# A change to a kernel

A Trainium2 kernel in raw Bass. Each change is traced through the code before it is run; then its result is given, and at the end why.

## The inputs

From the reference program:

~~~python
D_MODEL = 1024
BATCH = 1
SEQ = 512
DEPTH = 1
DEC_BATCH = 8
DEC_SEQ = 1
PAST_LEN = 2048
PAGE_SIZE = 128
H_A = 4
DK_A = 128
DV_A = 128
W_QK_A = H_A * DK_A
W_V_A = H_A * DV_A
C_CONV = 2 * W_QK_A + W_V_A
CONV_W = 4
CHUNK = 64
H_B = 8
HD_B = 64
W_B = H_B * HD_B
MOBA_BLOCK = 256
MOBA_TOPK = 3
Q_BLOCK = 64
ROPE_THETA = 500000.0
ROT_DIM = HD_B // 4
D_FF = 4 * D_MODEL
EPS = 1e-6
SPLIT_SIZES = (C_CONV, W_V_A, H_A, H_A, W_B, W_B, W_B, D_MODEL, D_MODEL)
N_IN = C_CONV + W_V_A + 2 * H_A + 3 * W_B + 2 * D_MODEL
F32 = jnp.float32
kernel_name = 'hybrid_gated_delta_moba_step'
_drawn_inputs = setup_inputs
def setup_inputs(seed: int = 0) -> dict:
    key = jax.random.key(seed)
    keys = jax.random.split(key, 20)
    n_pages = PAST_LEN // PAGE_SIZE
    n_pool = (DEC_BATCH * n_pages * 5) // 4
    def normal(k, shape, scale):
        return jax.random.normal(k, shape, F32) * scale
    def gain(k, shape):
        return 1.0 + normal(k, shape, 0.02)
    perm = jax.random.permutation(keys[4], n_pool)
    page_table = perm[:DEC_BATCH * n_pages].reshape(DEC_BATCH, n_pages).astype(jnp.int32)
    dt = jnp.exp(jax.random.uniform(keys[9], (DEPTH, H_A), F32, math.log(1e-3), math.log(1e-1)))
    return {
        'x_prompt': normal(keys[0], (BATCH, SEQ, D_MODEL), 1.0),
        'x_sample': normal(keys[1], (DEC_BATCH, DEC_SEQ, D_MODEL), 1.0),
        'cache_k': normal(keys[2], (DEPTH, n_pool, PAGE_SIZE, H_B, HD_B), 1.0),
        'cache_v': normal(keys[3], (DEPTH, n_pool, PAGE_SIZE, H_B, HD_B), 1.0),
        'page_table': page_table,
        'state_delta': normal(keys[5], (DEPTH, DEC_BATCH, H_A, DK_A, DV_A), 0.05),
        'state_conv': normal(keys[6], (DEPTH, DEC_BATCH, CONV_W - 1, C_CONV), 1.0),
        'norm1_w': gain(keys[7], (DEPTH, D_MODEL)),
        'w_in': normal(keys[8], (DEPTH, D_MODEL, N_IN), D_MODEL ** -0.5),
        'conv_w': normal(keys[10], (DEPTH, CONV_W, C_CONV), CONV_W ** -0.5),
        'a_log': jnp.log(jax.random.uniform(keys[11], (DEPTH, H_A), F32, 1.0, 16.0)),
        'dt_bias': dt + jnp.log(-jnp.expm1(-dt)),
        'delta_norm_w': gain(keys[12], (DEPTH, DV_A)),
        'w_proj_a': normal(keys[13], (DEPTH, W_V_A, D_MODEL), W_V_A ** -0.5),
        'w_proj_b': normal(keys[14], (DEPTH, W_B, D_MODEL), W_B ** -0.5),
        'w_out': normal(keys[15], (DEPTH, D_MODEL, D_MODEL), D_MODEL ** -0.5),
        'norm2_w': gain(keys[16], (DEPTH, D_MODEL)),
        'w_up': normal(keys[17], (DEPTH, D_MODEL, D_FF), D_MODEL ** -0.5),
        'w_down': normal(keys[18], (DEPTH, D_FF, D_MODEL), D_FF ** -0.5),
        'norm_f_w': gain(keys[19], (D_MODEL,)),
    }
def setup_inputs(seed=0):
    import zlib
    import numpy as np
    out = dict(_drawn_inputs(seed))
    spreads = {}
    factors = {'delta_norm_w': 65.478,
     'norm2_w': 9.353,
     'norm_f_w': 23.397,
     'cache_k': 4.447,
     'cache_v': 4.073}
    for name, (base, spread) in spreads.items():
        noise = np.random.default_rng([zlib.crc32(name.encode()), seed]).standard_normal(out[name].shape)
        drawn = base * np.exp(spread * noise) if base else spread * noise
        out[name] = jnp.asarray(drawn.astype(out[name].dtype))
    for name, factor in factors.items():
        out[name] = (out[name] * factor).astype(out[name].dtype)
    return out
~~~

## The kernel

This version passes the check below. Parts that the changes do not touch are left out, as marked.

~~~python
from contextlib import ExitStack
import numpy as np
import concourse.bass as bass
from concourse import mybir
ALU = mybir.AluOpType
ACT = mybir.ActivationFunctionType
AX = mybir.AxisListType
F32 = mybir.dt.float32
F32R = mybir.dt.float32r
I32 = mybir.dt.int32
U8 = mybir.dt.uint8
P = 128
# ... lines 13 to 15 left out
NT = SEQ + NS
KT = DM // P
# ... lines 18 to 43 left out
U_GATE = N1
U_MERGE = U_GATE + 16
U_OUT = U_MERGE + 8
U_MLP = U_OUT + 8
NU = U_MLP + 64
K_ID, K_ONE, K_TRI, K_PAST, K_LT8, K_ROPE = 0, 128, 256, 384, 896, 960
K_PAGE = K_ROPE + 5 * ROT
K_PICK = K_PAGE + HB
K_N = K_PICK + 4
LEVELS = 7
TILES = (4, 0, 1, 2, 3)
SPLIT_ORDER = (0, 2, 1, 3, 4, 6, 5, 7)
STAGES = (["sums", "decays", "turn", "products", "start"]
          + [f"{part}{lv}" for lv in range(1, LEVELS) for part in ("left", "right")]
          + ["inverse_k", "new_v", "new_state", "normalise", "turn_out", "keep_out"])
LAG = 4
def delta_order():
    slots = [[(stage, c) for c in range(p, NCH, 2) for stage in STAGES] for p in range(2)]
    n = len(slots[0])
    order = []
    for i in range(n + LAG):
        if i < n:
            order.append(slots[0][i])
        if i >= LAG:
            order.append(slots[1][i - LAG])
    return order
GROUPS = NS * NPAGE // 2
ROUNDS = GROUPS // 2
U_C, U_Z, U_TURN = 13, 25, 7
S_ROWS = 98
NC12, NWOVEN = U_Z - U_C, N1 - U_C
def keys_in_unit(u):
    return 2 if 7 <= u < 12 else 0
# ... lines 77 to 89 stand in the diff
                     ("sm_oms", 13), ("sel_turn", 15), ("sel_red", 16), ("sel2_turn", 17), ("select", 18), ("bias", 20),
# ... lines 91 to 97 stand in the diff
        fill[6 + half].append(("sm_rows", half))
# ... lines 99 to 106 stand in the diff
            if r == 15:
                fill[at + 2].append(("turn_values", 0))
    return fill
R_N1, R_N2, R_CW, R_DN, R_NF, R_N = 0, 8, 16, 64, 65, 73
def constants():
    i = np.arange(P)
    c = np.zeros((P, K_N), np.float32)
    c[:, K_ID:K_ID + P] = np.eye(P)
    c[:, K_ONE:K_ONE + P] = 1.0
    c[:, K_TRI:K_TRI + P] = i[:, None] <= i[None, :]
    c[:, K_PAST + SEQ - P:K_PAST + SEQ] = np.where(i[None, :] <= i[:, None], 0.0, -BIG)
    n = np.arange(8)
    c[:, K_LT8:K_LT8 + 64] = (n[None, :] < n[:, None]).reshape(1, 64)
    inv = np.exp(np.arange(HALF, dtype=np.float32) * np.float32(-2.0 * np.log(500000.0) / ROT))
    pos = np.full((5, P), PAST, np.float32)
    pos[:4] = np.arange(SEQ).reshape(4, P)
    ang = pos.T[:, :, None] * inv
    c[:, K_ROPE:K_PAGE] = np.concatenate([np.cos(ang), np.sin(ang)], -1).reshape(P, 5 * ROT)
    c[:, K_PAGE:K_PICK] = (i // 4 % HB)[:, None] == np.arange(HB)[None, :]
    c[:, K_PICK:] = ((i % 4) ^ (i // 32))[:, None] == np.arange(4)[None, :]
    m = np.zeros((P, LEVELS - 1, P), np.float32)
    for lv in range(LEVELS - 1):
        s = 1 << lv
        low = ((i[:, None] // s) % 2 == 1) & (i[None, :] // s == i[:, None] // s - 1)
        m[:, lv] = low.T if lv else low
    return c, m.reshape(P, (LEVELS - 1) * P)
class Link:
    def __init__(self, eng, sem):
        self.eng, self.sem, self.n = eng, sem, 0
# ... lines 136 to 139 left out
def hybrid_step(nc, const_f, const_m, x_prompt, x_sample, cache_k, cache_v, page_table, state_delta, state_conv,
# ... lines 141 to 148 left out
    with ExitStack() as ctx:
        pos = [16512]
        def at(name, shape, dt=F32, offset=None):
            size = int(np.prod(shape[1:])) * (1 if dt == U8 else 4)
            if offset is None:
                offset = pos[0]
                pos[0] += (size + 31) // 32 * 32
            return nc.alloc_sbuf_tensor_at(name, shape, dt, offset=offset)
# ... lines 157 to 166 left out
        gate_a = at("gate_a", [P, 8, NT], F32, ht_at)
# ... lines 168 to 234 left out
        xn = at("xn", [P, 2, NT], F32, r2 + 16640 + 4096)
        r1 = pos[0]
        ring = at("ring", [P, 4, 2, WB], F32, r1)
        lg = at("lg", [P, NS, HB, NPAGE], F32, r1 + 16384)
        mtv = at("mtv", [P, 4, WB], F32, r1 + 20480)
        cmf = at("cmf", [P, LEVELS - 1, P], F32, r1 + 20480)
        sq_ = [at("sqb0", [P, HA, DA], F32, r1 + 20480), at("sqb1", [P, HA, DA], F32, r1 + 26624)]
        st = at("st", [P, 2, HA, DA], F32, r1 + 22528)
        tm = at("tm", [P, NCH, CC], F32, r1 + 28672)
        xin = at("xin", [P, 5, DM], F32, r1 + 28672)
        wr = at("wr", [R_N, P], F32, r1 + 28672 + 20480)
        yn = at("yn", [P, 5, DM], F32, r1 + 28672 + 20480 + 512)
        state = at("state", [P, NS * HA, DA], F32, r2)
        dbc = at("dbc", [P, DA, NS * HA], F32, r2 + 16640)
        zs = at("zs", [P, 4, NT], F32, r1 + 53248)
        mts = at("mts", [NS, 3 * WB], F32, r1 + 53248)
        mq = at("mq", [P, 2, NT], F32, r1 + 77952)
        scr = at("scr", [3 * NS, CC], F32, r1 + 70144)
        rtmp = at("rtmp", [P, 2, SEQ], F32, r1 + 28672)
        otmp = at("otmp", [NS, WB], F32, r1 + 32768)
        qt = at("qt", [P, 4, SEQ], F32, r1 + 61568)
        kt = at("kt", [P, 4, SEQ], F32, r1 + 69760)
        d0 = r1 + 61568
        qgt = at("qgt", [P, 2, HA, P], F32, d0)
        Dm = at("Dm", [P, 2, HA, P], F32, d0 + 4096)
        Em = at("Em", [P, 2, HA, P], F32, d0 + 8192)
        An = at("An", [P, 2, HA, P], F32, d0 + 12288)
        qkt = at("qkt", [P, 2, HA, P], F32, d0 + 16384)
        sts = at("sts", [P, 4, HA, DA], F32, ht_at + 4 * NT * 4)
        sts6 = at("sts6", [P, HA, DA], F32, rb_at)
# ... lines 265 to 270 stand in the diff
        sgb = at("sgb", [P, NT], F32, r1 + 55328)
        mx_ = at("mx_", [P, NT], F32, r1 + 57408)
        sqh = at("sqh", [P, 2, NT], F32, r1 + 33280)
        ssum = at("ssum", [P, NT], F32, r1 + 37440)
        rel = at("rel", [P, 2, NT], F32, r1 + 39520)
        uu = at("uu", [P, 2, NT], F32, r1 + 43680)
        ys = at("ys", [NS, DM], F32, r1 + 61568)
        assert r1 + 82208 <= 229376, r1 + 82208
        ps = ctx.enter_context(nc.psum_tensor("ps", [P, 8 * 512], F32))
        def bank(b, n=512, rows=P):
            return ps[0:rows, b * 512:b * 512 + n]
        def unit_ps(b):
            return ps[:, b * 1024 + 256:b * 1024 + 256 + NT]
        ident, ones = cf[:, K_ID:K_ID + P], cf[:, K_ONE:K_ONE + P]
        def sem(name):
            return ctx.enter_context(nc.semaphore(name))
        def bc(ap, shape):
            return ap.broadcast_to(shape)
        (c_landed, x_landed0, x_landed1, x_landed2, x_landed3, x_landed4, pt_landed, st_landed, stored, stored_kv,
         stored_cs, ht_kept, ht_landed, id_landed, wr_landed, qb_kept, qb_landed, qb_rest) = [sem(n) for n in (
            "c_landed", "x_landed0", "x_landed1", "x_landed2", "x_landed3", "x_landed4", "pt_landed", "st_landed",
            "stored", "stored_kv", "stored_cs", "ht_kept", "ht_landed", "id_landed", "wr_landed", "qb_kept", "qb_landed", "qb_rest")]
        x_landed = [x_landed0, x_landed1, x_landed2, x_landed3, x_landed4]
        w_landed = [sem(f"w_landed{i}") for i in range(4)]
        kv_landed = [sem(f"kv_landed{i}") for i in range(4)]
        a_own, v_own, g_own = sem("a_own"), sem("v_own"), sem("g_own")
        w_split_hi, w_split_lo, unit_done = sem("w_split_hi"), sem("w_split_lo"), sem("unit_done")
        unit_out = sem("unit_out")
        names = """x_squares eps_set x_roots y_ready y_turned ht_turned ht_out xn_ready xh_out xl_out mq_turned mt_out mts_out vn_out rope_k
            k_prod k_red tap_out conv_out th_out silu_out tm_turned tm_out qk_turned qk_out att_sums att_max att_exp pt_turned
# ... lines 301 to 304 left out
            on_ready on_turned on_gated ona_h_out ona_l_out bd_out sd_out gate_out mix_ready
            mh_out ml_out h_out sq2_out ssum_ready hx_h hx_l rel_out relsq_out uu_ready uh_out ul_out yt_turned
            hw_out h_half sq_half sum_half yf_sums yf_root yf_inv ys_done y_act y_dve v_scaled vb_masked vb_turned att_norm att_turned""".split()
        S = {n: sem(n) for n in names}
# ... lines 309 to 318 left out
        once_at = {name: (engine, i) for engine, steps in once.items() for i, name in enumerate(steps)}
# ... lines 320 to 328 left out
        def w_source(u):
# ... lines 330 to 334 left out
            if u < U_MERGE:
                branch, j = divmod(u - U_GATE, 8)
# ... lines 337 to 343 left out
        def load_unit(eng, u):
            if u >= 4:
                eng.wait_ge(S_lo, u - 3)
            for half, src in enumerate(w_source(u)):
# ... lines 348 to 353 left out
                act.wait_ge(unit_done, base + (u - 1))
            act.activation(w_high[:, u % 2], w_raw[:, s], ACT.Copy).then_inc(S_hi, 1)
        def split_low(dve, u, base=0):
            dve.wait_ge(S_hi, base + (u + 1))
            dve.tensor_tensor(w_low[:, u % 2], w_raw[:, u % 4], w_high[:, u % 2].bitcast(F32),
                              ALU.subtract).then_inc(S_lo, 1)
        def product(pe, u, out, rhs_h, rhs_l, ks=range(KT), before_k=None, first=0, whole=None):
            n, last = whole or len(ks), None
            for i, k in enumerate(ks):
                if before_k is not None:
                    before_k(i)
                for w, x in ((w_high, rhs_h), (w_high, rhs_l), (w_low, rhs_h)):
                    for a, b in ((0, 256), (256, NT)):
                        last = pe.matmul(out[:, a:b], w[:, u % 2, k, :], x[:, i, a:b],
                                         start=(first + i == 0 and w is w_high and x is rhs_h),
                                         stop=(first + i == n - 1 and w is w_low), skip_group_check=True)
            return last
        def out_ps(j):
            return unit_ps((U_OUT + j) % 2 + (2 if j < 2 else 0))
        def score_bank(n, cols=512):
            return bank(4 + n % 2, cols)
        turn_bank, rows_bank = bank(6), bank(7)
        def woven_ps(m):
            return unit_ps((U_C + m) % 2)
        def turned_half(k, half):
            first = 2048 * (1 - half) + 256 * k
            return ps[:, first:first + 256]
        def token_half(ap, half):
            return ap[:, 256 * half:256 * half + 256]
# ... lines 383 to 389 stand in the diff
            return b + 1 + b // 4
        block = ctx.enter_context(nc.Block())
        @block.sync
        def _(sp):
            sp.dma_start(cf[:, 0:P], const_f[:, 0:P]).then_inc(id_landed, 16)
            sp.dma_start(xin[0:NS, 4, :], xs).then_inc(x_landed[4], 16)
            for t in range(4):
                sp.dma_start(xin[:, t, :], xp[t * P:(t + 1) * P, :]).then_inc(x_landed[t], 16)
            load_unit(sp, 0)
            load_unit(sp, 1)
            sp.dma_start(cf[:, P:], const_f[:, P:]).then_inc(c_landed, 16)
            sp.dma_start(cmf[:], const_m.rearrange("p (l c) -> p l c", l=LEVELS - 1)).then_inc(c_landed, 16)
            sp.dma_start(alog[:], bc(a_log, [P, HA])).then_inc(c_landed, 16)
            sp.dma_start(dtb[:], bc(dt_bias, [P, HA])).then_inc(c_landed, 16)
            sp.dma_start(scr[:], state_conv[0].rearrange("b i c -> (b i) c")).then_inc(c_landed, 16)
            load_unit(sp, 2)
            load_unit(sp, 3)
            sp.dma_start(pt[:], page_table.rearrange("b n -> (b n)").rearrange("(o n) -> o n", o=1)).then_inc(pt_landed, 16)
            sp.dma_start(sc_sample[0, :, 0:2, :], state_conv[0, :, 1:3, :]).then_inc(stored, 16)
            sp.wait_ge(pt_landed, 16)
            npool = cache_k.shape[1]
            def keep_queries():
                sp.wait_ge(*done("rope_q"))
                sp.dma_start(qb_dram, mts[:, 0:WB]).then_inc(qb_kept, 16)
                sp.wait_ge(qb_kept, 16)
                for first, last, landed in ((0, 1, qb_landed), (1, NS, qb_rest)):
                    sp.dma_start(qb[:, first:last].rearrange("p b c -> p (b c)"),
                                 bc(qb_dram[first:last].rearrange("(o b) c -> o (b c)", o=1), [P, (last - first) * WB]))\
                        .then_inc(landed, 16)
# ... lines 419 to 443 left out
            for n in range(NA):
                if n and n % 2 == 0 and U_C + 5 + n // 2 < U_GATE + 4:
# ... lines 446 to 509 left out
            for i, (t, half) in enumerate(((3, 0), (3, 512), (1, 0), (1, 512))):
# ... lines 511 to 520 left out
        def _(g):
# ... lines 522 to 593 left out
            behind[KEYS_BEFORE] = U_GATE + 2
# ... lines 595 to 656 left out
        def _(act):
# ... lines 658 to 666 left out
            for i, t in enumerate(TILES):
                n = P if t < 4 else NS
                act.wait_ge(x_landed[t], 16)
                A(junk[0:n, :], xin[0:n, t, :], ACT.Square, scale=DM ** -0.5, accum_out=ss[0:n, t:t + 1])\
# ... lines 671 to 677 left out
            for half in range(2):
                act.wait_ge(S["y_turned"], 3 + 2 * half)
                for i, k in enumerate(SPLIT_ORDER):
                    act.wait_ge(S["xl_out"], KT * half + max(i, 1))
                    A(token_half(xh[:, k], half), turned_half(k, half), ACT.Copy,
                      scale=fw[:, R_N1 + k:R_N1 + k + 1]).then_inc(S["xh_out"], 1)
# ... lines 684 to 702 left out
            m_of = {u: (j if kind == "q" else 4 + j if kind == "k" else 8 + j)
                    for u, (kind, j, _) in enumerate(UNITS1) if kind in "qkv"}
            def head_out(n):
                act.wait_ge(S["qk_turned"], n + 1)
                A((qt if n < 4 else kt)[:, n % 4], bank(7), ACT.Copy, scale=ATT_SCALE if n < 4 else 1.0)\
                    .then_inc(S["qk_out"], 1)
            for u, (kind, j, _) in enumerate(UNITS1[:U_C]):
# ... lines 710 to 729 left out
                else:
                    A(baf[:], unit_ps(u % 2)[0:8, :], ACT.Copy).then_inc(unit_out, 1)
# ... lines 732 to 734 left out
                if u == 7:
                    act.wait_ge(*done("ba_out"))
                    A(beta[:], ba[:, :, 0:HA], ACT.Tanh, scale=0.5).then_inc(*did("sig_out"))
                    link(A(alog[:], alog[:], ACT.Exp))
                    act.wait_ge(*done("sp_in"))
                    link(A(gt[:], gt[:], ACT.Exp, scale=-1.0))
# ... lines 741 to 747 left out
            def conv_taps(m):
# ... lines 749 to 751 left out
                A(cvr[:, m % 2], woven_ps(m)[:, 0:SEQ], ACT.Copy, scale=fw[:, R_CW + 36 + m:R_CW + 37 + m])\
                    .then_inc(S["tap_out"], 1)
                A(tail[:, m], woven_ps(m)[:, SEQ - 3:NT], ACT.Copy).then_inc(unit_out, 1)
            def conv_tanh(m):
                act.wait_ge(S["conv_out"], m + 1)
                act.wait_ge(unit_out, U_C + m + 1)
                A(woven_ps(m)[:, 0:SEQ], cvr[:, m % 2], ACT.Tanh).then_inc(S["th_out"], 1)
            def z_tanh(m):
                act.wait_ge(unit_done, U_C + m + 1)
                A(zs[:, m - NC12], woven_ps(m), ACT.Tanh, scale=0.5).then_inc(unit_out, 1)
# ... lines 762 to 767 left out
            def exp_scores(n):
# ... lines 769 to 774 left out
                A(prob[:, n % 2, 0:N], score_bank(n, N), ACT.Exp, scale=-1.0, bias=nbias[:, n % 3:n % 3 + 1],
# ... lines 776 to 785 left out
            for n in range(NA):
# ... lines 787 to 810 left out
                if n == 26:
                    act.wait_ge(S["bd_out"], 1)
                    A(xp4[:, :, :, 0], cvs[:], ACT.Tanh).then_inc(*did("sm_tanh"))
# ... lines 814 to 821 left out
                        act.wait_ge(S["tm_out"], 8)
                    A(sqc[:].rearrange("p a d -> p (a d)"), tm[:, c, 0:2 * HA * DA], ACT.Square).then_inc(S["sq_out"], 1)
                if n == 3:
                    act.wait_ge(S["mt_out"], 12)
                    act.wait_ge(S["mts_out"], 12)
                    act.dma_start(v_prompt[0, 0].rearrange("(t p) h d -> p t (h d)", p=P), mtv[:])\
                        .then_inc(stored_kv, 16)
                    act.dma_start(v_sample[0].rearrange("b s h d -> (b s) (h d)"), mts[:, 2 * WB:])\
                        .then_inc(stored_kv, 16)
                if h == TURN_AT and q_t >= 1:
                    attention_high(q_t - 1)
            act.wait_ge(*done("sm_sums"))
            A(bank(4, 64), bank(4, 64), ACT.Sqrt, bias=eps[:])
            act.wait_ge(S["sq_red"], NCH)
            A(qks[:], qks[:], ACT.Sqrt, bias=eps[:]).then_inc(*did("ssr_out"))
            A(ss[:, 0:1], eps[:], ACT.Tanh)
            act.wait_ge(S["k_scaled"], 1)
            for i, scaled in ((0, "q_scaled"), (1, "k_scaled")):
                for h in range(HA):
                    part = tm[:, 1, i * 512 + h * DA:i * 512 + (h + 1) * DA]
                    last = A(part, part, ACT.Copy, scale=qks[:, 1, HA * i + h:HA * i + h + 1])
                last.then_inc(S[scaled], 1)
            act.wait_ge(S["pt_turned"], NA)
            act.wait_ge(S["att_pv"], NA)
            act.wait_ge(S["tm_turned"], NC12)
            def gate(n):
                u = U_GATE + n
                if n < 12:
                    load_unit(act, u + 4)
# ... lines 851 to 857 stand in the diff
            def by_head(ap):
                return ap.rearrange("p (h c) -> p h c", h=HA)
            def decays(c):
                p, X = c % 2, by_head(slot_banks(c % 2)[0])
                act.wait_ge(S["gb_sums"], c + 1)
                if c >= 2:
                    act.wait_ge(S["ona_l_out"], c - 1)
                A(glx[:, c, 0:HA], X[:, :, P - 1], ACT.Exp).then_inc(S["dec_in"], 1)
                for h in range(HA):
                    last = A(An[:, p, h], X[:, h], ACT.Abs, scale=-1.0, bias=gc[:, c, h:h + 1])
                last.then_inc(S["dec_in"], 1)
                act.wait_ge(S["dec_in"], 2 * c + 2)
                A(An[:, p], An[:, p], ACT.Exp, scale=-1.0).then_inc(S["dec_n"], 1)
                act.wait_ge(S["dec_n"], c + 1)
                A(glx[:, c, HA:], An[:, p, :, P - 1], ACT.Copy).then_inc(S["gl_out"], 1)
                if c < 2:
                    act.wait_ge(S["q_scaled"], c + 1)
                    for h in range(HA):
                        last = A(sq_[p][:, h], tm[:, c, h * DA:(h + 1) * DA], ACT.Copy, scale=egc[:, c, h:h + 1])
                    last.then_inc(S["qg_scaled"], 1)
            filled = delta_fill()
            for i, (stage, c) in enumerate(delta_order()):
                p, rep = c % 2, c // 2
                lv = int(stage[-1]) if stage[-1].isdigit() else 0
                n_lv = (LEVELS - 1) * rep + lv
                X, Y = (by_head(b) for b in slot_banks(p))
                if stage == "decays":
                    if c != 2:
                        decays(c)
# ... lines 887 to 925 left out
                elif stage == "keep_out":
# ... lines 927 to 930 left out
                    if c == 0:
                        A(ss[:, 0:1], eps[:], ACT.Tanh)
                for what, k in filled[i]:
                    if what == "gate" and k % 4 == 3:
                        gate(k // 4)
                    elif what == "sm_rows":
                        act.wait_ge(*done(f"sm_kv{k}"))
                        act.wait_ge(S["k_prod"], 40)
                        A(srow[:, k], bank(6 + k, 512, S_ROWS), ACT.Copy).then_inc(*did(f"sm_rows{k}"))
                    elif what == "sm_osq":
                        act.wait_ge(*done("sm_dlt"))
                        A(sn[:], so[:], ACT.Square).then_inc(*did("sm_osq"))
                    elif what == "sm_oroot":
                        act.wait_ge(*done("sm_oms"))
                        A(sn[:], sn[:], ACT.Sqrt).then_inc(*did("sm_oroot"))
                    elif what == "sm_oh":
                        act.wait_ge(*done("sm_on"))
                        A(ona_h[:, :, SEQ:NT], sn[:].rearrange("p (h b) -> p h b", h=HA), ACT.Copy).then_inc(*did("sm_oh"))
                    elif what == "lg_exp":
                        act.wait_ge(*done("lg_biased"))
                        A(lg[:], lg[:], ACT.Exp, scale=ATT_SCALE).then_inc(*did("lg_exp"))
                        A(own[:], own[:], ACT.Exp, scale=ATT_SCALE).then_inc(*did("own_exp"))
                    elif what == "tail_out":
                        act.wait_ge(*done(f"tail_turned{k}"))
                        act.wait_ge(S["k_prod"], 24)
                        A(cst[:, 512 * k:512 * k + 512], bank(6, 512, 3 + NS), ACT.Copy).then_inc(*did(f"tail_out{k}"))
                        if k == 2:
                            act.wait_ge(*done("tail_out2"))
                            act.dma_start(sc_prompt[0, 0], cst[0:3, :]).then_inc(stored_cs, 16)
                            act.dma_start(sc_sample[0, :, 2, :], cst[3:3 + NS, :]).then_inc(stored_cs, 16)
# ... lines 961 to 967 stand in the diff
            gate(15)
            for j in range(8):
                split_high(act, U_MERGE + j + 2)
                act.wait_ge(S["mix_ready"], j + 1)
                A(mh[:, j], mx_[:], ACT.Copy, scale=0.5).then_inc(S["mh_out"], 1)
            for j in range(8):
                split_high(act, U_OUT + j + 2)
                act.wait_ge(S["h_out"], j + 1)
                if j >= 2:
                    act.wait_ge(S["ssum_ready"], j - 1)
                A(sqh[:, j % 2], ht[:, j], ACT.Square).then_inc(S["sq2_out"], 1)
                A(xh[:, j], ht[:, j], ACT.Copy, scale=fw[:, R_N2 + j:R_N2 + j + 1]).then_inc(S["hx_h"], 1)
            def mlp(g, last=False):
                for i in range(16):
                    if 1 <= i <= 8:
                        act.wait_ge(S["uu_ready"], g * 8 + i)
                        A(mh[:, i - 1], uu[:, (i - 1) % 2], ACT.Copy).then_inc(S["uh_out"], 1)
                    if not (last and i >= 14):
                        split_high(act, U_MLP + i + 2, g * 16)
                    if i < 8:
                        act.wait_ge(unit_done, g * 16 + (U_MLP + i + 1))
                        A(rel[:, i % 2], unit_ps((U_MLP + i) % 2), ACT.Relu).then_inc(S["rel_out"], 1)
                        act.wait_ge(S["rel_out"], g * 8 + (i + 1))
                        A(rel[:, i % 2], rel[:, i % 2], ACT.Square).then_inc(S["relsq_out"], 1)
                    if last and i >= 8:
                        j = i - 8
                        if j >= 2:
                            act.wait_ge(S["ssum_ready"], 8 + j - 1)
                        if j == 7:
# ... lines 997 to 1003 left out
                        A(hw[:, j], ht[:, j], ACT.Copy, scale=fw[:, R_NF + j:R_NF + j + 1]).then_inc(S["hw_out"], 1)
# ... lines 1005 to 1011 left out
            A(rstd[:, 0:4], ps[:, 1024:1028], ACT.Sqrt, bias=eps[:], scale=1.0 / DM).then_inc(S["yf_root"], 1)
            A(rstd[0:NS, 4:5], ps[0:NS, 1028:1029], ACT.Sqrt, bias=eps[0:NS], scale=1.0 / DM).then_inc(S["yf_root"], 1)
            act.wait_ge(S["yf_inv"], 1)
            for i, (t, turned, first) in enumerate(((0, 2, 0), (2, 4, 1024))):
                act.wait_ge(S["yt_turned"], turned)
                A(yy[:, t], ps[:, first:first + DM], ACT.Copy, scale=rstd[:, t:t + 1]).then_inc(S["y_act"], 1)
# ... lines 1018 to 1020 left out
        def _(v):
            link = Link(v, v_own)
            TT, TS, STT = v.tensor_tensor, v.tensor_scalar, v.scalar_tensor_tensor
            link(v.memset(ba[:], 0.0))
            v.memset(eps[:], EPS).then_inc(S["eps_set"], 1)
            for i, t in enumerate(TILES):
# ... lines 1027 to 1044 left out
            split_low(v, 0)
            for half in range(2):
                for i, k in enumerate(SPLIT_ORDER):
                    v.wait_ge(S["xh_out"], KT * half + i + 2)
                    STT(token_half(xl[:, k], half), turned_half(k, half), fw[:, R_N1 + k:R_N1 + k + 1],
                        token_half(xh[:, k], half).bitcast(F32), ALU.mult, ALU.subtract).then_inc(S["xl_out"], 1)
            split_low(v, 1)
# ... lines 1052 to 1089 left out
            def conv(m):
# ... lines 1091 to 1094 left out
                for back in (1, 2, 3):
                    ins = STT(c[:, back:SEQ], x[:, 0:SEQ - back], w[3 - back], c[:, back:SEQ], ALU.mult, ALU.add)
# ... lines 1097 to 1100 left out
            def conv_silu(m):
                v.wait_ge(S["th_out"], m + 1)
                v.wait_ge(S["conv_out"], m + 1)
                STT(cvr[:, m % 2], woven_ps(m)[:, 0:SEQ], 1.0, cvr[:, m % 2], ALU.add, ALU.mult)\
                    .then_inc(S["silu_out"], 1)
            def z_silu(m):
                v.wait_ge(unit_out, U_C + m + 1)
                STT(zs[:, m - NC12], zs[:, m - NC12], 1.0, woven_ps(m), ALU.add, ALU.mult)\
                    .then_inc(*did(f"z_out{m - NC12}"))
            n_red = 0
            for u, (kind, j, _) in enumerate(UNITS1[:U_C]):
                if u != 4:
                    split_low(v, u + 2)
                if u == 4:
                    v.wait_ge(S["mts_out"], 4)
                    sample_rotate().then_inc(*did("rope_q"))
                    split_low(v, u + 2)
# ... lines 1118 to 1168 left out
            for n in range(NA):
# ... lines 1170 to 1175 left out
                if n % 2 == 0 and n:
# ... lines 1177 to 1180 left out
                    split_low(v, U_C + m + 2)
# ... lines 1182 to 1207 left out
            split_low(v, U_GATE + 1)
# ... lines 1209 to 1241 left out
            def new_gated():
# ... lines 1243 to 1245 left out
                STT(sn[:].rearrange("p (h b) -> p h b", h=HA), so[:].rearrange("p (b h) -> p h b", h=HA),
# ... lines 1247 to 1312 left out
            def keep_values(b):
# ... lines 1314 to 1319 left out
                else:
                    v.wait_ge(S["vb_masked"], masked(b - 1))
                    STT(vb[:], bank(6), pick, vb[:], ALU.mult, ALU.add).then_inc(S["vb_masked"], 1)
# ... lines 1323 to 1331 left out
            for i, (stage, c) in enumerate(delta_order()):
# ... lines 1333 to 1340 left out
                elif stage == "products":
# ... lines 1342 to 1344 left out
                    for h in range(HA):
                        ins = STT(An[:, p, h], Y[:, h], nbeta[:, c, h:h + 1], An[:, p, h],
# ... lines 1347 to 1364 left out
                elif stage == "new_state":
# ... lines 1366 to 1368 left out
                    else:
# ... lines 1370 to 1372 left out
                        for h in range(HA):
                            ins = STT(st[:, (c + 1) % 2, h], st[:, c % 2, h], glx[:, c, h:h + 1],
# ... lines 1375 to 1383 left out
                elif stage == "keep_out":
                    v.wait_ge(S["on_turned"], c + 1)
                    for h in range(HA):
                        ins = STT(An[:, p, h], Y[:, h], fw[:, R_DN:R_DN + 1],
# ... lines 1388 to 1391 left out
                       ALU.subtract).then_inc(S["ona_l_out"], 1)
                for what, n in filled[i]:
                    if what == "key":
                        reduce_keys(KEYS_BEFORE + n, 1)
                    elif what == "low":
                        split_low(v, U_GATE + n)
                    elif what == "sm_prep":
                        new_rows()
                    elif what == "sm_bc":
                        new_factors()
                    elif what == "sm_delta":
                        new_outputs()
                    elif what == "sm_oms":
                        new_means()
                    elif what == "sm_on":
                        new_gated()
                    elif what == "sm_onl":
                        new_low()
                    elif what == "sel_red":
                        reduce_pages()
                    elif what == "select":
                        select_blocks()
                    elif what == "lg_bias":
                        bias_scores()
                    elif what == "row_sums":
                        sum_rows()
                    elif what == "den_out":
                        denominators()
                    elif what == "mask":
# ... lines 1421 to 1430 stand in the diff
            link(v.tensor_copy(o_s[:].rearrange("p c (q b) -> p q c b", q=2), bank(7, 4 * NS).rearrange("p (q c b) -> p q c b", q=2, c=4)))
            v.wait_ge(S["vn_out"], 4)
            for hh in range(2):
                sl = slice(64 * hh, 64 * hh + 64)
                w_own = s3[sl, :].rearrange("p (b c e) -> p c b e", b=NS, e=2)[:, :, :, hh]
                w_den = s4[sl, :].rearrange("p (b c e) -> p c b e", b=NS, e=2)[:, :, :, hh]
                o4 = s5[sl, :].rearrange("p (c b) -> p c b", c=4)
                link(TT(o4, w_own, vnew_s[sl], ALU.mult))
                link(TT(o4, o4, o_s[sl], ALU.add))
                link(TT(s6[sl, :].rearrange("p (c b) -> p c b", c=4), o4, w_den, ALU.mult))
            v.wait_ge(v_own, link.n)
            v.tensor_copy(s4[:, 0:32], s6[:]).then_inc(*did("os_ready"))
            v.wait_ge(*done("os_h"))
            TT(onb_l[:, :, SEQ:NT], s4[:, 0:32].rearrange("p (c b) -> p c b", c=4), onb_h[:, :, SEQ:NT].bitcast(F32),
               ALU.subtract).then_inc(*did("os_l"))
            split_low(v, U_MERGE + 1)
            v.wait_ge(stored, 32)
            for j in range(8):
                u = U_MERGE + j
                v.wait_ge(unit_done, u + 1)
# ... lines 1451 to 1457 stand in the diff
                if j < 7:
                    split_low(v, u + 2)
                v.wait_ge(S["mix_ready"], j + 1)
                v.wait_ge(S["mh_out"], j + 1)
                STT(ml[:, j], mx_[:], 0.5, mh[:, j].bitcast(F32), ALU.mult, ALU.subtract).then_inc(S["ml_out"], 1)
                v.wait_ge(S["ml_out"], j + 1)
            split_low(v, U_OUT + 1)
            for j in range(8):
                v.wait_ge(unit_done, U_OUT + j + 1)
                v.wait_ge(ht_landed, 16 * (j + 1))
                TT(ht[:, j], out_ps(j), ht[:, j], ALU.add).then_inc(S["h_out"], 1)
                split_low(v, U_OUT + j + 2)
                v.wait_ge(S["sq2_out"], j + 1)
                if j == 0:
                    v.tensor_copy(ssum[:], sqh[:, 0]).then_inc(S["ssum_ready"], 1)
                else:
                    v.wait_ge(S["ssum_ready"], j)
                    TT(ssum[:], ssum[:], sqh[:, j % 2], ALU.add).then_inc(S["ssum_ready"], 1)
                v.wait_ge(S["hx_h"], j + 1)
                STT(xl[:, j], ht[:, j], fw[:, R_N2 + j:R_N2 + j + 1], xh[:, j].bitcast(F32), ALU.mult, ALU.subtract)\
                    .then_inc(S["hx_l"], 1)
            v.wait_ge(*done("ss_sums"))
            link(TS(rb[:], unit_ps(2), 1.0 / DM, EPS, ALU.mult, ALU.add))
            v.reciprocal(rb[:], rb[:]).then_inc(*did("inv_ready"))
            v.wait_ge(*done("inv_ready"))
            def mlp(g, last=False):
                for i in range(16):
                    if 1 <= i <= 8:
                        v.wait_ge(S["uh_out"], g * 8 + i)
                        TT(ml[:, i - 1], uu[:, (i - 1) % 2], mh[:, i - 1].bitcast(F32), ALU.subtract)\
                            .then_inc(S["ul_out"], 1)
                    if i >= 8:
                        j = i - 8
                        v.wait_ge(unit_done, g * 16 + (U_MLP + i + 1))
                        if last and j == 7:
                            TT(ht[:, 7, 0:256], unit_ps((U_MLP + i) % 2)[:, 0:256], ht[:, 7, 0:256], ALU.add)\
                                .then_inc(S["h_half"], 1)
                            TT(ht[:, 7, 256:NT], unit_ps((U_MLP + i) % 2)[:, 256:NT], ht[:, 7, 256:NT], ALU.add)\
                                .then_inc(S["h_out"], 1)
                        else:
                            TT(ht[:, j], unit_ps((U_MLP + i) % 2), ht[:, j], ALU.add).then_inc(S["h_out"], 1)
                    if not (last and i >= 14):
                        split_low(v, U_MLP + i + 2, g * 16)
# ... lines 1501 to 1535 left out
        def _(pe):
            mm, tr = pe.matmul, pe.transpose
            def turn4(dst_bank, srcs, n=P):
                for i, s in enumerate(srcs):
# ... lines 1540 to 1542 left out
            for i, t in enumerate(TILES):
# ... lines 1544 to 1565 left out
            def first_unit():
                pe.wait_ge(S["xl_out"], 1 + KT)
                for half, (a, b) in enumerate(((0, 256), (256, NT))):
                    for i, k in enumerate(SPLIT_ORDER):
# ... lines 1570 to 1611 left out
            for u, (kind, j, _) in enumerate(UNITS1[:U_C]):
# ... lines 1613 to 1626 left out
                else:
                    product(pe, u, unit_ps(u % 2), xh, xl, before_k=between).then_inc(unit_done, 1)
# ... lines 1629 to 1653 left out
            def gate(n, first=0, last=KT):
                u = U_GATE + n
                if first == 0:
                    pe.wait_ge(S_lo, u + 1)
                    if n < 2:
                        pe.wait_ge(*done(f"z_out{2 + n}"))
                    else:
                        pe.wait_ge(S["gate_out"], n if n < GATES_DELTA else n - 1)
                end = product(pe, u, gate_ps(n), xh[:, first:last], xl[:, first:last], range(first, last),
                              whole=KT, first=first)
                if last == KT:
                    end.then_inc(unit_done, 1)
# ... lines 1666 to 1732 left out
            gate(0, 0, 2)
            pv_prompt(NA - 1)
            gate(0, 2, 8)
            gate(1, 0, 2)
# ... lines 1737 to 1806 left out
            def value_round(n):
                b, part = divmod(n, 4)
                if n == 0:
                    pe.wait_ge(*done("lg_exp"))
                elif part == 0:
                    pe.wait_ge(S["vb_masked"], masked(b - 1))
                for g in (2 * n, 2 * n + 1):
                    pe.wait_ge(kv_landed[g % 4], 32 * (2 * NS + g // 4 + 1))
                    for i in range(2):
                        strip = 2 * (g % 2) + i
                        last = mm(bank(6)[32 * strip:32 * strip + 32, :],
                                  lg[:, b].rearrange("p h (s r) -> p r (h s)", r=4)[:, part],
                                  ring[:, g % 4, i, :], start=(part == 0), stop=(part == 3), skip_group_check=True)
                    last.then_inc(S["pv_done"], 1)
            def heads(out, pairs):
                for h in range(HA):
                    for i, (left, right) in enumerate(pairs):
# ... lines 1824 to 1835 left out
            def turn_heads(out, srcs):
                for h, src in enumerate(srcs):
# ... lines 1838 to 1840 left out
            for i, (stage, c) in enumerate(delta_order()):
# ... lines 1842 to 1847 left out
                if stage == "sums":
                    if c >= 2:
                        pe.wait_ge(S["s_out"], c - 1)
                    elif c == 0:
                        pe.wait_ge(S["gate_out"], 1)
# ... lines 1853 to 1918 left out
                    from_state = [(lambda h: qgt[:, p, h], lambda h: st[:, c % 2, h])] if c else []
                    heads(Y, from_state + [(lambda h: qkt[:, p, h], lambda h: An[:, p, h])])\
                        .then_inc(S["o_sums"], 1)
                elif stage == "turn_out":
                    pe.wait_ge(S["on_ready"], c + 1)
                    turn_heads(Y, [sq_[p][:, h] for h in range(HA)]).then_inc(S["on_turned"], 1)
                for what, k in filled[i]:
                    if what == "gate":
                        gate(k // 4, 2 * (k % 4), 2 * (k % 4) + 2)
                    elif what == "sm_bcast":
                        spread_factors()
                    elif what == "sm_kv":
                        state_products(k)
                    elif what == "sm_turn":
                        turn_state_rows()
                    elif what == "sm_osum":
                        sum_outputs()
                    elif what == "sel_turn":
                        turn_scores()
                    elif what == "sel2_turn":
                        turn_pages()
                    elif what == "bias":
                        spread_bias()
                    elif what == "den":
                        sum_weights()
                    elif what == "tail":
                        turn_tail(k)
                    elif what == "round":
                        value_round(k)
# ... lines 1948 to 1964 stand in the diff
            gate(15, 4, 8)
            pe.wait_ge(*done("os_l"))
            for j in range(8):
                u, b = U_MERGE + j, 2 * (1 - j % 2)
                pe.wait_ge(S_lo, u + 1)
                if j == 1:
                    pe.wait_ge(S["gate_out"], 16)
                elif j >= 2:
                    pe.wait_ge(S["mix_ready"], j - 1)
                product(pe, u, unit_ps(b), ona_h, ona_l, range(4))
                product(pe, u, unit_ps(b + 1), onb_h, onb_l, range(4, 8)).then_inc(unit_done, 1)
            for j in range(8):
                u = U_OUT + j
                pe.wait_ge(S_lo, u + 1)
                if j >= 4:
                    pe.wait_ge(S["h_out"], j - 1)
                else:
                    pe.wait_ge(S["mix_ready"], 7 if j < 2 else 8)
                product(pe, u, out_ps(j), mh, ml,
                        before_k=(lambda k: pe.wait_ge(S["ml_out"], k + 1)) if j == 0 else None).then_inc(unit_done, 1)
            def mlp(g):
                for i in range(16):
                    u = U_MLP + i
                    pe.wait_ge(S_lo, g * 16 + (u + 1))
                    if i < 2 or i >= 10:
                        pe.wait_ge(S["h_out"], g * 8 + (7 + i if i < 2 else 8 + i - 9))
                    else:
                        pe.wait_ge(S["rel_out"], g * 8 + (i - 1))
                    wait_u = (lambda k: pe.wait_ge(S["ul_out"], g * 8 + (k + 1))) if i == 8 else None
# ... lines 1994 to 1996 left out
                    product(pe, u, unit_ps(u % 2), rh, rl, before_k=wait_u).then_inc(unit_done, 1)
                    if i == 0 and isinstance(g, int):
                        pe.wait_ge(S["ssum_ready"], 8)
                        for a, b in ((0, 256), (256, NT)):
                            last = mm(unit_ps(2)[:, a:b], ones, ssum[:, a:b], start=True, stop=True)
# ... lines 2002 to 2037 left out
def kernel(**inputs):
# ... lines 2039 to 2048 left out
    for i, shape in enumerate(_OUTS):
# ... lines 2050 to 2053 left out
~~~

## The check

Each version is built for the chip and then run in the instruction-level simulator with its race detector on. The run must end, and the outputs must be finite and agree with the reference within bounds. A version can fail by a data race, a semaphore race, a deadlock, NaN or inf, wrong values, a read of memory that it has not written, or a refusal by the build. The simulator fills memory that was never written with NaN and refuses most reads of bytes that still belong to an earlier tile.

## Change 1, to the kernel above

~~~diff
--- before.py
+++ after.py
@@ -77,13 +77,13 @@
 def keys_in_step(n):
     return 2 if n % 8 == 5 or n >= 24 and n % 2 else 1
 KEYS_BEFORE = sum(keys_in_unit(u) for u in range(U_C)) + sum(keys_in_step(n) for n in range(NA))
-ROUNDS_DELTA = 26
-GATES_DELTA = 9
+ROUND_ITEMS = (24, 27, 29, 31, 33, 38, 40, 42, 45, 48, 50, 54, 56, 58, 62, 66, 69, 72, 75, 78, 80, 81, 84, 87)
+GATES_DELTA = 10
 def delta_fill():
     fill = [[] for _ in range(len(delta_order()))]
     for i in range(GROUPS - KEYS_BEFORE):
         fill[i - (i >= 9)].append(("key", i))
-    quarters = [0, 1, 1, 2, 2, 3, 3, 6, 8, 9, 10, 11, 13, 14, 16, 17, 18, 19, 20, 21, 36, 42, 43, 45, 46, 47, 48, 82, 83, 88, 89]
+    quarters = [0, 1, 1, 2, 2, 3, 3, 6, 8, 9, 10, 11, 13, 14, 16, 17, 18, 19, 20, 21, 28, 30, 32, 39, 41, 47, 50, 55, 58, 62, 68, 72, 75, 81, 84]
     for i, at in enumerate(quarters):
         fill[at].append(("gate", 5 + i))
     for name, at in (("sm_prep", 2), ("sm_bcast", 4), ("sm_bc", 4), ("sm_turn", 8), ("sm_delta", 9), ("sm_osq", 10), ("sm_osum", 12),
@@ -91,7 +91,7 @@
                      ("lg_bias", 21), ("lg_exp", 21), ("row_sums", 22), ("den", 25), ("den_out", 26), ("sm_oroot", 36), ("sm_on", 39),
                      ("sm_oh", 40), ("sm_onl", 41)):
         fill[at].append((name, 0))
-    for u, at in ((3, 3), (4, 6), (5, 14), (6, 19), (7, 30), (8, 47), (9, 60)):
+    for u, at in ((3, 3), (4, 6), (5, 14), (6, 19), (7, 29), (8, 43), (9, 57), (10, 74)):
         fill[at].insert(0, ("low", u))
     for half in range(2):
         fill[5 + half].append(("sm_kv", half))
@@ -99,8 +99,7 @@
     for k in range(3):
         fill[11 + k].append(("tail", k))
         fill[12 + k].append(("tail_out", k))
-    for r in range(ROUNDS_DELTA):
-        at = 24 + 13 * r // 5 + (r == 24)
+    for r, at in enumerate(ROUND_ITEMS):
         fill[at].append(("round", r))
         if r % 4 == 3:
             fill[at + 1].append(("mask", r // 4))
@@ -265,6 +264,7 @@
         sts7 = at("sts7", [P, HA, DA], F32, ht_at + 3 * NT * 4)
         sqc = at("sqc", [P, 2 * HA, DA], F32, d0 + 16384)
         gate_b = at("gate_b", [P, 8, NT], F32, d0)
+        gate_9 = at("gate_9", [P, NT], F32, r1 + 33280)
         mh = at("mh", [P, KT, NT], F32R, r1)
         ml = at("ml", [P, KT, NT], F32R, r1 + 16640)
         sga = at("sga", [P, NT], F32, r1 + 53248)
@@ -383,7 +383,9 @@
         def mix_ps(u):
             return unit_ps(u % 2 if u else 3)
         def gate_ps(n):
-            return unit_ps(0 if 0 < n < GATES_DELTA else 1 if n == 0 else n % 2)
+            return unit_ps(0 if 0 < n < GATES_DELTA else 1 if n == 0 else (n + 1) % 2)
+        def kept_gate(n):
+            return gate_a[:, n] if n < 8 else gate_9[:] if n == 9 else gate_b[:, n - 8]
         def slot_banks(p):
             return bank(2 + 2 * p), bank(3 + 2 * p)
         def masked(b):
@@ -851,7 +853,7 @@
                 act.wait_ge(unit_done, u + 1)
                 if n == 3:
                     act.wait_ge(*done("sm_kv1"))
-                A((gate_a if n < 8 else gate_b)[:, n % 8], gate_ps(n), ACT.Tanh, scale=0.5).then_inc(S["gate_out"], 1)
+                A(kept_gate(n), gate_ps(n), ACT.Tanh, scale=0.5).then_inc(S["gate_out"], 1)
                 split_high(act, u + 2)
             gate(0)
             attention_high(3)
@@ -961,7 +963,7 @@
             act.wait_ge(S["s_out"], NCH)
             act.dma_start(sd_prompt[0, 0].rearrange("h d e -> d h e"), st[:, NCH % 2]).then_inc(stored, 16)
             act.wait_ge(S["ona_l_out"], NCH)
-            for n in range(9, 15):
+            for n in range(10, 15):
                 gate(n)
             act.wait_ge(*done("os_ready"))
             A(onb_h[:, :, SEQ:NT], s4[:, 0:32].rearrange("p (c b) -> p c b", c=4), ACT.Copy).then_inc(*did("os_h"))
@@ -1421,10 +1423,10 @@
                         keep_values(n)
                 if i == 0:
                     split_low(v, U_GATE + 2)
-            split_low(v, U_GATE + 10)
             split_low(v, U_GATE + 11)
+            split_low(v, U_GATE + 12)
             keep_values(6)
-            for u in range(U_GATE + 12, U_GATE + 17):
+            for u in range(U_GATE + 13, U_GATE + 17):
                 split_low(v, u)
             keep_values(7)
             v.wait_ge(S["vb_turned"], 2)
@@ -1451,7 +1453,7 @@
                 v.wait_ge(S["gate_out"], 16)
                 b = 2 * (1 - j % 2)
                 link(STT(sga[:], gate_a[:, j], 1.0, unit_ps(b), ALU.add, ALU.mult))
-                link(STT(sgb[:], gate_b[:, j], 1.0, unit_ps(b + 1), ALU.add, ALU.mult))
+                link(STT(sgb[:], kept_gate(8 + j), 1.0, unit_ps(b + 1), ALU.add, ALU.mult))
                 if j >= 1:
                     v.wait_ge(S["mh_out"], j)
                 TT(mx_[:], sga[:], sgb[:], ALU.add).then_inc(S["mix_ready"], 1)
@@ -1948,17 +1950,23 @@
                     elif what == "turn_values":
                         turn_values(k)
             pe.wait_ge(S["on_gated"], NCH - 1)
-            gate(9)
+            value_round(24)
+            gate(10, 0, 6)
+            value_round(25)
+            gate(10, 6, 8)
+            gate(11, 0, 4)
             value_round(26)
-            gate(10)
+            gate(11, 4, 8)
+            gate(12, 0, 2)
             value_round(27)
-            gate(11)
+            gate(12, 2, 8)
             value_round(28)
-            gate(12)
+            gate(13, 0, 4)
             value_round(29)
-            gate(13)
+            gate(13, 4, 8)
+            gate(14, 0, 2)
             value_round(30)
-            gate(14)
+            gate(14, 2, 8)
             value_round(31)
             gate(15, 0, 4)
             turn_values(1)
~~~

### Trace

1. Hunks in diff order.
   - `ROUND_ITEMS` (24 entries) replaces the 26 round formula, and `GATES_DELTA` goes from 9 to 10. `quarters` grows from 31 to 35 entries, with its tail moved.
   - `low` 7, 8, 9 move to items 29, 43, 57, and a `low` 10 appears at 74.
   - Round items come from the tuple, with the mask at `at + 1` and turn_values at `at + 2`.
   - New buffer `gate_9` is at r1+33280.
   - `gate_ps` parity is flipped for n >= 10, and `kept_gate` picks gate_a, gate_9 or gate_b.
   - ScalarE's tanh writes `kept_gate(n)`, and its tail loop starts at 10.
   - VectorE's tail splits become 11, 12, mask 6, 13..16. The merge reads `kept_gate(8 + j)`.
   - TensorE's tail becomes rounds 24..31 interleaved with quarters of gates 10..14.

2. Positions of the stages. STAGES has 5 + 12 + 6 = 23 entries, so each slot has 46, and LAG = 4. Slot 0 entry i is at item i for i < 4, and at 4 + 2(i-4) afterwards. Slot 1 entry j is at 5 + 2j up to j = 41 (item 87), then 88..91. There are 92 items in all. Chunk 2 starts at entry 23 (item 42), with inverse_k at 76, new_v at 78, new_state at 80 and normalise at 82. Chunk 3 starts at 51, with new_v at 87, new_state at 88 and normalise at 89.

3. Positions of the gates. Items are k = 5 + i. New list: k = 28 at 39, 29 at 41, 30 at 47, 31 at 50; k = 32 at 55, 33 at 58, 34 at 62, 35 at 68; k = 36 at 72, 37 at 75, 38 at 81, 39 at 84. So gate 7 ends at 50, gate 8 at 68 and gate 9 at 84. In the old list k = 35 was entry 30, at 89, so gate 8 ended at 89.

4. Do the low splits match? `split_low` 9 at 57 needs split_high 9, issued by ScalarE's gate(7) at 50. Low 10 at 74 needs gate(8) at 68. Low 11 in the tail needs gate(9) at 84. Each producer comes before its consumer, so no cycle arises here.

5. Is `gate_9` free? NT = 520, so a row is 2080 bytes and gate_9 covers r1+33280..35360. `tm` at r1+28672 has 6144 bytes per chunk: gate_9 touches the end of chunk 0 (28672..34816) and 544 bytes of chunk 1. Its tanh comes at item 84. Chunk 0's last stage is entry 22 (item 40), and chunk 1's last stage is item 49. `ml` ends at 16640 + 16640 = 33280, exactly below it. `sqh` at 33280 is written after `h_out` >= 1, which VectorE raises after all merge reads. `otmp` also overlaps; its uses are in left-out lines. On the printed lines gate_9 is sound.

6. Where does gate 8 go now? `kept_gate(8)` is neither n < 8 nor n == 9, so it is `gate_b[:, 0]`. gate_b is at d0, so the row fills d0..d0+2080. `qgt = at("qgt", [P, 2, HA, P], F32, d0)` has slot 0 at d0..d0+2048 and slot 1 at d0+2048..4096. Gate 8 therefore covers all of qgt slot 0 and the first 8 floats of slot 1 head 0. The question is whether qgt is dead by item 68.

7. Readers of qgt: `from_state = [(lambda h: qgt[:, p, h], lambda h: st[:, c % 2, h])] if c else []`, then `heads(Y, from_state + [(... qkt[:, p, h], ... An[:, p, h])])` with `o_sums`. This is the chunk's output sum. It uses An after the new values exist and stands just before turn_out, so for chunk 2 it cannot come before item 78; by the stage order it is at 80 or 82. For chunk 3 it is at 87 or later. Slot 0 is p = 0, which is chunk 2. Gate 8's tanh is at 68, ahead of both reads. The old place, 89, came after TensorE had issued them.

8. Does any wait hold the tanh back? ScalarE's gate prints `act.wait_ge(unit_done, u + 1)` and, for n == 3 only, sm_kv1, behind `load_unit`'s wait on `S_lo`. unit_done is raised by the last matmul of gate 8, which TensorE issues at item 68; gate 8's waits, on `S_lo` and gate_out 8, stand at its first quarter, item 55. Nothing there waits for chunk 2's o_sums. The opposite order is in fact forced: TensorE's gate(9) at item 72 executes `pe.wait_ge(S["gate_out"], n if n < GATES_DELTA else n - 1)` = 9, so the tanh of gate 8 has finished before TensorE passes item 72, and so before the read at 80 or 82.

9. Could qgt slot 0 be written for chunk 2 only after 68? The copy's lines are left out. If it is early, the read gets tanh values in place of the turned scaled queries. If it is late, it overwrites the kept gate 8, and the merge at j = 0 reads `kept_gate(8)` as query data. Both orders spoil an output. With an early copy every access pair seems ordered: copy, then TensorE's progress, then unit_done, tanh, gate_out, read. So the damage shows as values rather than as a race. A late copy by VectorE might lack an edge against the tanh; the printed lines do not settle that.

10. Size of the damage. Chunk 2 covers prompt rows 256..383, all four heads. Their state term becomes st times numbers within ±1 of another layout. The sum is then normalised and multiplied by delta_norm_w, scaled by about 65, so it reaches y_prompt at full size. The values are finite, since tanh is bounded.

11. PSUM banks. gate_ps(9) is unit_ps(0), columns 256..775, banks 0 and 1, apart from the slot banks 2..5. Gate 10 takes unit_ps(1), banks 2 and 3, after `on_gated` >= 3, so chunk 2's reads of them are past. Gate 11 in unit_ps(0) waits gate_out 10, which is gate 9 drained. Gate 15 is in unit_ps(0), and merge j = 0 uses banks 4..7. Merge j = 1 waits gate_out 16. This is sound.

12. Tail cycle check. Round 24 waits mask 5, placed at item 88. Round 28 waits mask 6, which VectorE reaches after low 11 and 12. Low 12 needs gate 10, finished before round 26. Mask 7 follows low 13..16, whose last needs gate 14, done before round 31. Nothing waits in a ring. Partial gates cover k 0..8 for each n: 0-6-8, 0-4-8, 0-2-8, 0-4-8, 0-2-8. Rounds 24..31 complete the 32.

13. Weighing. The run should build and reach its end. Gate 8 kept at d0 while chunk 2's qgt is still needed is met on every schedule, because gate 9's own wait forces the write before the read. A race report is a lesser possibility through the unseen qgt copy. The forecast is finite but wrong prompt outputs.

Verdict before the run: it gives wrong values (chance of passing: 4 in 100).

### Result

The version read memory that it had not written, or went out of bounds.

~~~text
RuntimeError: Attempt to read data for sbuf tensor qgt_144 (id: 101) accessed memory that's potentially conflicting with
  - gate_b_153 (line 155, 
~~~

## Trying a fix

Steps 6 to 8 found it: `qgt_144` (id 101) is read where gate 8's row of `gate_b_153` already lies at d0. The message is cut after "line 155", its own line number. Only gate 8 needs another row; `gate_b` still serves gates 10 to 15.

~~~diff
--- before.py
+++ after.py
@@ -266,4 +266,5 @@
         gate_b = at("gate_b", [P, 8, NT], F32, d0)
         gate_9 = at("gate_9", [P, NT], F32, r1 + 33280)
+        gate_8 = at("gate_8", [P, NT], F32, r1 + 35360)
         mh = at("mh", [P, KT, NT], F32R, r1)
         ml = at("ml", [P, KT, NT], F32R, r1 + 16640)
@@ -386,5 +387,5 @@
             return unit_ps(0 if 0 < n < GATES_DELTA else 1 if n == 0 else (n + 1) % 2)
         def kept_gate(n):
-            return gate_a[:, n] if n < 8 else gate_9[:] if n == 9 else gate_b[:, n - 8]
+            return gate_a[:, n] if n < 8 else gate_8[:] if n == 8 else gate_9[:] if n == 9 else gate_b[:, n - 8]
         def slot_banks(p):
             return bank(2 + 2 * p), bank(3 + 2 * p)
~~~

The row r1+35360..37440 follows `gate_9`, ends where `ssum` starts, and lies in chunk 1's part of `tm`, whose stages end at item 49, before the tanh at 68. `sqh` takes both rows only after the merge. `gate_b` is then first written after `ona_l_out` reaches NCH. The risks are a left-out late reader of `tm` chunk 1, and a fault in the new round order that this stop hid. Passing is likely. Chance of passing: 82 in 100.

The patched version passed the check.

The run confirms that moving gate 8 to its own row cures the fault; the patched version was not run on a chip. It keeps gate 8 at item 68 and all of the new schedule, and adds no wait. Its cost is 2080 more bytes of `tm`'s dead area. The message's "line 155" is likely `return nc.alloc_sbuf_tensor_at(name, shape, dt, offset=offset)`, which is line 156 of the listing and stands one line up after the change.

## Why change 1 failed

The deciding rule comes from the stated check: the simulator refuses most reads of bytes that still belong to an earlier tile. The run shows it applied to tensors placed by `at(...)` over one address: `qgt` was read where `gate_b` had written last.

Before the change, k = 35 stood at item 89. That was after chunk 2's output sum and behind TensorE's own progress through chunk 3.

A chip would be harmed too (not run): the same semaphores order the overwrite before the read, so tanh values would enter the state product.

The trace in hindsight. The cause was reached in steps 6 to 8, and these deciding steps hold. The false step is the last one, with step 9's "So the damage shows as values rather than as a race" and step 10 leading into it: "The run should build and reach its end."

That assumed the simulator would let a read of overwritten bytes proceed and would only compare outputs afterwards. The check's own text lists such a read as refused. Once step 8 had shown the order to be forced, the refusal came before any value could be compared.

Step 9 also left open a copy of the queries later than the tanh. The refused read met the gate's bytes, so the tanh was the later writer there. The message does not show whether that read was chunk 2's, of slot 0, or chunk 3's, of the first 8 floats of slot 1; the lines that copy the queries are left out. The trace named no second fault, and the patched version's pass showed none.

To carry over. When a write is moved earlier in a schedule where named buffers share an offset, compare its new item with the last read under the other name. If that read is forced to come later, and the bytes are not written again under its name in between, forecast for most reads the simulator's refusal ahead of wrong values.
